# A change to a kernel

A Trainium2 kernel in raw Bass. Each change is traced through the code before it is run; then its result is given, and at the end why.

## The inputs

From the reference program:

~~~python
D_MODEL = 1024
BATCH = 1
SEQ = 512
DEPTH = 2
GRID_W = 64
CTX_LEN = 256
N_MIXERS = 2
RET_HEADS = 4
RET_QK_DIM = D_MODEL // RET_HEADS
RET_V_DIM = 2 * D_MODEL // RET_HEADS
RET_CHUNK = 128
ROPE_BASE = 10000.0
NA_HEADS = 16
NA_HEAD_DIM = D_MODEL // NA_HEADS
NA_MAX_KH = 8
NA_KW = 16
FFN_DIM = 2816
CONV_W = 3
NORM_EPS = 1e-6
kernel_name = "hybrid_retention_natten_convffn_dit"
_drawn_inputs = setup_inputs
def setup_inputs(seed: int = 0) -> dict:
    key = jax.random.key(seed)
    ks = jax.random.split(key, 24)
    f32 = jnp.float32
    n_ret = (DEPTH + 1) // 2
    n_na = DEPTH // 2
    kh = min(NA_MAX_KH, SEQ // GRID_W)
    nrm = lambda k, shape, fan_in: jax.random.normal(k, shape, f32) * fan_in ** -0.5
    hk = RET_HEADS * RET_QK_DIM
    hv = RET_HEADS * RET_V_DIM
    dlog0 = jnp.asarray(np.log(-np.log(1.0 - 2.0 ** (-5.0 - np.arange(RET_HEADS)))).astype(np.float32))
    return {
        "x": jax.random.normal(ks[0], (BATCH, SEQ, D_MODEL), f32),
        "c": jax.random.normal(ks[1], (BATCH, D_MODEL), f32),
        "ctx": jax.random.normal(ks[2], (BATCH, CTX_LEN, D_MODEL), f32),
        "c_ctx": jax.random.normal(ks[3], (D_MODEL,), f32),
        "ada_w": nrm(ks[4], (DEPTH, D_MODEL, 6 * D_MODEL), D_MODEL),
        "ada_b": 0.02 * jax.random.normal(ks[5], (DEPTH, 6 * D_MODEL), f32),
        "norm1_w": 1.0 + 0.02 * jax.random.normal(ks[6], (DEPTH, D_MODEL), f32),
        "norm2_w": 1.0 + 0.02 * jax.random.normal(ks[7], (DEPTH, D_MODEL), f32),
        "ret_w_in": nrm(ks[8], (n_ret, D_MODEL, 2 * hk + 2 * hv), D_MODEL),
        "ret_decay_fwd": dlog0[None] + 0.01 * jax.random.normal(ks[9], (n_ret, RET_HEADS), f32),
        "ret_decay_bwd": dlog0[None] + 0.01 * jax.random.normal(ks[10], (n_ret, RET_HEADS), f32),
        "ret_w_out": nrm(ks[11], (n_ret, hv, D_MODEL), hv),
        "na_w_qkv": nrm(ks[12], (n_na, D_MODEL, 3 * D_MODEL), D_MODEL),
        "na_rpb": 0.02 * jax.random.normal(ks[13], (n_na, NA_HEADS, 2 * kh - 1, 2 * NA_KW - 1), f32),
        "na_w_out": nrm(ks[14], (n_na, D_MODEL, D_MODEL), D_MODEL),
        "ffn_w_up": nrm(ks[15], (DEPTH, D_MODEL, 2 * FFN_DIM), D_MODEL),
        "ffn_conv_w": nrm(ks[16], (DEPTH, CONV_W, 2 * FFN_DIM), CONV_W),
        "ffn_conv_b": 0.02 * jax.random.normal(ks[17], (DEPTH, 2 * FFN_DIM), f32),
        "ffn_w_down": nrm(ks[18], (DEPTH, FFN_DIM, D_MODEL), FFN_DIM),
        "final_norm_w": 1.0 + 0.02 * jax.random.normal(ks[19], (D_MODEL,), f32),
    }
def setup_inputs(seed=0):
    import zlib
    import numpy as np
    out = dict(_drawn_inputs(seed))
    spreads = {}
    factors = {'norm1_w': 2.852,
     'norm2_w': 3.109,
     'na_rpb': 49.229,
     'ffn_conv_b': 3.662,
     'final_norm_w': 7.915}
    for name, (base, spread) in spreads.items():
        noise = np.random.default_rng([zlib.crc32(name.encode()), seed]).standard_normal(out[name].shape)
        drawn = base * np.exp(spread * noise) if base else spread * noise
        out[name] = __import__('jax').numpy.asarray(drawn.astype(out[name].dtype))
    for name, factor in factors.items():
        out[name] = (out[name] * factor).astype(out[name].dtype)
    return out
~~~

## The kernel

This version passes the check below. Parts that the changes do not touch are left out, as marked.

~~~python
from contextlib import ExitStack, contextmanager
import numpy as np
import concourse.bass as bass
from concourse import mybir
F32 = mybir.dt.float32
F32R = mybir.dt.float32r
ALU = mybir.AluOpType
ACT = mybir.ActivationFunctionType
P = 128
D = 1024
KC = D // P
LAT, CTX = 512, 256
TOK = LAT + CTX
ROWS, COLS = LAT // 64, 64
EPS = 1e-6
RH, RQK, RV = 4, 256, 512
VC = RV // P
TT = TOK // P
NH, ND, NKW = 16, 64, 16
NP = NH // 2
QB = 4
# ... lines 22 to 27 left out
PARTS = ((0, LAT, 0), (LAT, CTX, 1))
# ... lines 29 to 39 left out
    def up(self, k=1):
        self.n += k
        return self.now()
# ... lines 43 to 45 left out
def turns(eng, trips, steps):
    was = [(t, t.base, t.n) for t, _ in steps]
    with eng.Fori(0, trips) as i:
        for t, k in steps:
            t.base, t.n = eng.snap(i * k + t.now()), 0
        yield i
        left = [(j, t.n, k) for j, (t, k) in enumerate(steps) if t.n != k]
        assert not left, f"tallies (index, made, promised): {left}"
    for (t, base, n), (_, k) in zip(was, steps):
        t.base, t.n = base, n + trips * k
class AccLine:
    def __init__(self):
        self.full, self.taken, self.turn = Tally(), (Tally(), Tally()), 0
    def next(self, counted=True):
        i = self.turn
        self.turn = 1 - i
        full = self.full.up() if counted else None
        began = self.taken[i].began()
        before = self.taken[i].now()
        return i, full, (before if began else None), self.taken[i].up()
    def next_at(self, i):
        turn, self.turn = self.turn, i
        got = self.next()
        self.turn = turn
        return got
    def steps_at(self, tiles0, tiles1):
        return [(self.full, tiles0 + tiles1), (self.taken[0], tiles0), (self.taken[1], tiles1)]
    def steps(self, tiles, extra0=0):
        assert tiles % 2 == 0
        return [(self.full, tiles + extra0), (self.taken[0], tiles // 2 + extra0), (self.taken[1], tiles // 2)]
def backbone(nc, x_in, weights, ada_first, ada, cond_rows, small_in, bias_in, masks_in, park, out):
    ctx = ExitStack()
    with ctx:
        def sem(name):
            return ctx.enter_context(nc.semaphore(name))
        def sb(name, shape, dt=F32, stack=ctx):
            return stack.enter_context(nc.sbuf_tensor(name, shape, dt))
# ... lines 83 to 86 left out
        h_hi = sb("h_hi", [P, KC, TOK], F32R)
        h_lo = sb("h_lo", [P, KC, TOK], F32R)
# ... lines 89 to 92 left out
        mod = sb("mod", [P, 2, 48, 2])
# ... lines 94 to 97 left out
        ss = sb("ss", [P, TOK])
        S = [sb(f"scratch{i}", [P, 1024 if i == 3 else 896]) for i in range(4)]
# ... lines 100 to 133 left out
        with ExitStack() as stage:
# ... lines 135 to 137 left out
            nk_hi = sb("nk_hi", [P, 2, TOK], F32R, stage)
            nk_lo = sb("nk_lo", [P, 2, TOK], F32R, stage)
# ... lines 140 to 143 left out
            no_hi = sb("no_hi", [P, NP, LAT], F32R, stage)
            no_lo = sb("no_lo", [P, NP, LAT], F32R, stage)
            top = sb("top", [P, 2, 8], stack=stage)
        acc = [ctx.enter_context(nc.psum_tensor(f"acc{i}", [P, 2 * LAT], F32)) for i in range(2)]
        o_ps = ctx.enter_context(nc.psum_tensor("o_ps", [P, VC, LAT], F32))
        side = [o_ps[:, 2 * i:2 * i + 2, :].rearrange("p a t -> p (a t)") for i in range(2)]
        acc_full = sem("acc_full")
        acc_taken = [sem("acc_taken0"), sem("acc_taken1")]
        const_in, x_loaded, masks_loaded = sem("const_in"), sem("x_loaded"), sem("masks_loaded")
        raw_in = [sem("raw_in0"), sem("raw_in1")]
        hi_split, lo_split = sem("hi_split"), sem("lo_split")
        ada_start_in = [sem(f"ada_start_in{i}") for i in range(4)]
        rows_in, ada_in, ada_used, ada_started = sem("rows_in"), sem("ada_in"), sem("ada_used"), sem("ada_started")
        side_full, side_taken = sem("side_full"), [sem("side_taken0"), sem("side_taken1")]
        set_up = sem("set_up")
        cond_done = sem("cond_done")
        vec_step = sem("vec_step")
        sq_done, sq_added = sem("sq_done"), sem("sq_added")
        norm_t, h_hi_done, h_lo_done = sem("norm_t"), sem("h_hi_done"), sem("h_lo_done")
        dist_ready, decay_exp = sem("dist_ready"), sem("decay_exp")
        v_hi_done = sem("v_hi_done")
        rope_done, qk_hi_done = sem("rope_done"), sem("qk_hi_done")
        p_hi_done, p_lo_done, pv_done, o_taken = sem("p_hi_done"), sem("p_lo_done"), sem("pv_done"), sem("o_taken")
# ... lines 167 to 173 stand in the diff
        npv_done, no_taken = sem("npv_done"), sem("no_taken")
        q_full, q_taken = sem("q_full"), sem("q_taken")
        x_ready, x_out = sem("x_ready"), sem("x_out")
        SCORES = [(LAT + P * j, LAT, CTX, near, 384 - P * j, 4 + j) for j in range(2)]
        SCORES += [(P * j, 0, LAT, near, 384 - P * j, j) for j in range(4)]
        SCORES += [(LAT + P * j, 0, LAT, far, P - P * j, 4 + j) for j in range(2)]
        HEAD_CHUNKS = 12
        HEAD_TILES = 4 + 4 + 8 + 4
        HEAD_SIDE = 4
        block = ctx.enter_context(nc.Block())
        @block.sync
        def _(sp):
# ... lines 186 to 195 left out
            with sp.Fori(1, CHUNKS // 2) as i:
                for slot in range(2):
                    sp.wait_ge(lo_split, i * 2 + (slot - 1))
                    sp.dma_start(raw[slot][:, :], weights[bass.ds(i * 2 + slot, 1), :, :].rearrange("a p n -> p (a n)"))\
# ... lines 200 to 205 left out
        def _(pool):
# ... lines 207 to 210 left out
            with pool.Fori(1, 80) as i:
                pool.wait_ge(ada_used, i)
                pool.dma_start(ada_raw[:, :], ada[bass.ds(i, 1), :, :].rearrange("a p n -> p (a n)")).then_inc(ada_in, 16)
# ... lines 214 to 220 left out
            pool.dma_start(park, x[:, :, 0:LAT]).then_inc(parked, 16)
            rels, biases, taken = Tally(), Tally(), Tally()
            def load_rel(c, hh):
                pool.dma_start(rel[hh][:, :], bias_in[bass.ds(c * 2 + hh, 1), :, :].rearrange("a p n -> p (a n)"))\
                    .then_inc(rel_in, 16)
            def make_bias(hh):
                for m, (lo, n) in enumerate(((64, 192), (0, 256), (0, 192))):
                    nc.gpsimd.tensor_tensor(bias[hh][:, m, 0:n], rel[hh][:, lo:lo + n], masks[:, m, lo:lo + n], ALU.add)\
                        .then_inc(bias_done, 1)
# ... lines 230 to 233 left out
            pool.wait_ge(set_up, 2 + len(zeros))
            pool.wait_ge(rel_in, rels.up(32))
            make_bias(0)
            make_bias(1)
            with turns(pool, NP - 1, [(rels, 32), (biases, 6), (taken, 8)]) as c:
                pool.wait_ge(bias_done, biases.now())
                load_rel(c + 1, 0)
                load_rel(c + 1, 1)
                pool.wait_ge(rel_in, rels.up(32))
                for hh in range(2):
                    pool.wait_ge(s_taken, taken.up(4) + 1)
# ... lines 245 to 251 stand in the diff
            chunk = Tally()
            squares_added, h_split, p_split, o_left, gates_split, act_split = Tally(), Tally(), Tally(), Tally(), Tally(), Tally()
            slot, opened, value_tiles = [0], [None], {}
            def open_acc(counted=True):
                i, _, before, after = A.next(counted)
                if before is not None:
                    pe.wait_ge(acc_taken[i], before)
                opened[0] = (i, after)
                return acc[i]
            def open_side(got):
                i, _, before, after = got
                if before is not None:
                    pe.wait_ge(side_taken[i], before)
                return side[i]
            def next_chunk():
                pe.wait_ge(lo_split, chunk.up())
                i = slot[0]
                slot[0] = 1 - i
                return w_hi[i], w_lo[i]
            def product(tile, w, blocks, hi, lo, parts, ready=None):
                last = len(blocks) - 1
                for n, b in enumerate(blocks):
                    if ready is not None:
                        ready(n)
                    for m, (wt, mv) in enumerate(((w[0], hi), (w[0], lo), (w[1], hi))):
                        for c0, cn, _ in parts:
                            mm = nc.tensor.matmul(tile[:, c0:c0 + cn], wt[:, b * P:(b + 1) * P], mv[:, n, c0:c0 + cn],
                                                  start=(n == 0 and m == 0), stop=(n == last and m == 2))
                mm.then_inc(acc_full, 1)
            def project(hi, lo, parts, ready=None):
                w = next_chunk()
                product(open_acc(), w, range(KC), hi, lo, parts, ready)
# ... lines 284 to 296 left out
            def ones_tile(n, parts, on_side=False):
                pe.wait_ge(sq_added, squares_added.up(n))
# ... lines 299 to 301 left out
                mm.then_inc(side_full if on_side else acc_full, 1)
# ... lines 303 to 326 left out
            def turn_values(vc):
                i, after = value_tiles[vc]
                pe.wait_ge(acc_taken[i], after)
# ... lines 330 to 333 left out
            def scores(i):
# ... lines 335 to 340 left out
                mm.then_inc(acc_full, 1)
# ... lines 342 to 351 left out
            def head_attention():
                split_done = [A.taken[i].now() for i in range(2)]
                project(h_hi, h_lo, PARTS)
                for i in range(2):
                    pe.wait_ge(acc_taken[i], split_done[i])
# ... lines 357 to 374 left out
            def out_projection():
                pe.wait_ge(gate_lo, gates_split.up(VC))
                hi = vg_hi[:, :].rearrange("p (k t) -> p k t", k=VC)
                lo = vg_lo[:, :].rearrange("p (k t) -> p k t", k=VC)
# ... lines 379 to 401 left out
            def block_scores(i):
                hh, a = divmod(i, QB)
                pe.wait_ge(s_taken, s_left.now() + max(i, 1))
                tile = o_ps[:, 1 + i % 2, :]
                q = nq[:, hh, a * P:(a + 1) * P]
                w0, wn = WIN[a][0] * ROWS, WIN[a][1] * ROWS
                for c0, k0, n in ((0, w0, wn), (wn, LAT, CTX)):
                    for m, nk in enumerate((nk_hi, nk_lo)):
                        mm = nc.tensor.matmul(tile[:, c0:c0 + n], q, nk[:, hh, k0:k0 + n], start=(m == 0), stop=(m == 1))
                mm.then_inc(s_full, 1)
            def turn_probs(i):
                a = i % QB
                pe.wait_ge(prob_done, probs_ready.up())
                tile = open_at(0)
                for t in range(TILES[a][1] + 2):
                    mm = nc.tensor.transpose(tile[:, t * P:(t + 1) * P], prob[a][:, t * P:(t + 1) * P], ident)
                mm.then_inc(acc_full, 1)
            def pair_values(hh):
                pe.wait_ge(acc_taken[0], A.taken[0].now())
                if hh == 0:
                    pe.wait_ge(no_taken, pairs_done.now() + 1)
                for n, t in enumerate((4, 5, 0, 1, 2, 3)):
                    a0, a1 = (0, QB) if t >= 4 else (max(0, t - 1), min(QB, t + 2))
                    for m, (vt, pt) in enumerate(((nv_hi, pt_hi), (nv_hi, pt_lo), (nv_lo, pt_hi))):
                        mm = nc.tensor.matmul(o_ps[:, 0, a0 * P:a1 * P], vt[:, t, hh, :], pt[:, t, a0 * P:a1 * P],
                                              start=(hh == 0 and n == 0 and m == 0),
                                              stop=(hh == 1 and n == 5 and m == 2))
                mm.then_inc(npv_done, 1)
            LATENT = PARTS[:1]
            def open_at(i):
                _, _, before, after = A.next_at(i)
                pe.wait_ge(acc_taken[i], before)
# ... lines 434 to 444 stand in the diff
                if n1 == KC:
# ... lines 446 to 457 stand in the diff
                    mm = nc.tensor.transpose(tile[:, t * P:(t + 1) * P], S[2][:, t * P:(t + 1) * P], ident)
                mm.then_inc(acc_full, 1)
            def pair(following):
                pe.wait_ge(acc_taken[1], A.taken[1].now())
                pe.wait_ge(q_taken, q_left.now())
                block_scores(0)
                block_scores(1)
# ... lines 465 to 476 stand in the diff
                        if i < 2:
                            part(v, 4 + 2 * i, 6 + 2 * i)
# ... lines 479 to 499 stand in the diff
            head_attention()
            steps = [(chunk, 16), (squares_added, VC), (p_split, 8), (o_left, 2), (gates_split, VC)]
            with turns(pe, RH - 1, A.steps(HEAD_TILES + 8) + B.steps(HEAD_SIDE, 1) + steps):
                head_front(None, False)
                head_attention()
            out_projection()
            ones_tile(KC, PARTS)
            ffn(PARTS)
            ones_tile(KC, PARTS)
            ready = h_ready(h_split.now())
            part(values_or_keys(), 0, KC, ready)
            part(values_or_keys(), 0, KC)
            part(queries(), 0, KC)
            pe.wait_ge(set_up, 10)
            turn_pair_values()
            pair(True)
            steps = [(chunk, 6), (s_left, 16), (probs_ready, 16), (pairs_done, 2), (q_left, 2)]
            with turns(pe, (NP - 2) // 2, A.steps_at(18, 4) + steps):
                for _ in range(2):
# ... lines 519 to 526 stand in the diff
            ffn(LATENT)
            ones_tile(KC, LATENT)
        @block.scalar
        def _(act):
            A, B = AccLine(), AccLine()
            raws, slot = [Tally(), Tally()], [0]
            squares_added, normed, dists, ropes, p_split, value_steps, o_left = (Tally() for _ in range(7))
            gated_chunks, gates_split, convs, products, decays = Tally(), Tally(), Tally(), Tally(), Tally()
            def split():
                i = slot[0]
                slot[0] = 1 - i
                act.wait_ge(raw_in[i], raws[i].up(16))
                nc.scalar.activation(w_hi[i][:, :], raw[i][:, :], ACT.Copy).then_inc(hi_split, 1)
            def wait_full():
                i, full, _, after = A.next()
                act.wait_ge(acc_full, full)
                return i, acc[i]
            def wait_after():
                i, full, _, after = A.next()
                act.wait_ge(acc_full, full)
                return i, after
            def wait_side(got):
                i, full, _, _ = got
                act.wait_ge(side_full, full)
                return i, side[i]
            def squares(src, n, width):
                for k in range(n):
                    if k >= 2:
                        act.wait_ge(sq_added, squares_added.now() + k - 1)
                    nc.scalar.activation(S[k % 2][:, 0:width], src[:, k, 0:width], ACT.Square).then_inc(sq_done, 1)
                squares_added.up(n)
            def root(n, width, on_side=False):
                i, tile = wait_side(B.next_at(0)) if on_side else wait_full()
                nc.scalar.activation(ss[:, 0:width], tile[:, 0:width], ACT.Sqrt, bias=EPS, scale=1.0 / n)\
                  .then_inc((side_taken if on_side else acc_taken)[i], 1)
            def x_final():
                act.wait_ge(acc_taken[0], A.taken[0].now())
                act.wait_ge(acc_taken[1], A.taken[1].now())
            def final_square(i, after, m0, j, width):
                act.wait_ge(acc_taken[i], after)
                act.wait_ge(sq_added, squares_added.up() - 2)
                xm = x[:, bass.ds(m0 + j, 1), 0:width].rearrange("p a t -> p (a t)")
                nc.scalar.activation(S[j % 2][:, 0:width], xm, ACT.Square)\
                  .then_inc(sq_done, 1)
            def norm(layer, shift, parts, rooted=False):
# ... lines 572 to 574 left out
                for k in range(KC):
                    act.wait_ge(norm_t, normed.up())
                    for c0, cn, c in parts:
                        ins = nc.scalar.activation(h_hi[:, k, c0:c0 + cn], S[2 + k % 2][:, c0:c0 + cn], ACT.Identity,
                                                   bias=mod[:, layer, shift + k, c:c + 1])
                    ins.then_inc(h_hi_done, 1)
            def take_value(vc):
                i, tile = wait_full()
                nc.scalar.activation(vo[:, vc, :], tile[:, 0:TOK], ACT.Copy).then_inc(acc_taken[i], 1)
# ... lines 584 to 589 left out
            def key_hi(j):
                i, tile = wait_full()
                nc.scalar.activation(qk_hi[:, j, LAT:TOK], tile[:, LAT:TOK], ACT.Copy).then_inc(qk_hi_done, 1)
                split()
                act.wait_ge(rope_done, ropes.up())
                nc.scalar.activation(qk_hi[:, j, 0:LAT], S[2][:, 0:LAT], ACT.Copy).then_inc(qk_hi_done, 1)
# ... lines 596 to 623 left out
            def gate(g, i, tile):
                nc.scalar.activation(S[2 + g % 2][:, 0:TOK], tile[:, 0:TOK], ACT.Silu).then_inc(acc_taken[i], 1)
                split()
            def head_attention():
# ... lines 628 to 630 left out
                act.wait_ge(acc_taken[1 - i], queries_taken)
# ... lines 632 to 649 left out
                def gated_hi(g):
                    act.wait_ge(gate_mul, gated_chunks.up())
                    nc.scalar.activation(vg_hi[:, g * TOK:(g + 1) * TOK], vo[:, g, :], ACT.Copy).then_inc(gate_hi, 1)
# ... lines 653 to 661 left out
            def ffn(layer, parts, ends):
                width = parts[-1][0] + parts[-1][1]
                for n, size in enumerate(GROUPS):
                    with turns(act, size, A.steps(2) + [(raws[0], 16), (raws[1], 16), (convs, 2), (products, 1)]) as f:
                        nc.scalar.activation(nothing[:, :], silu_c[:, 0, 0:1], ACT.Silu)
                        for j in range(2):
# ... lines 668 to 671 left out
                            for c0, cn, c in parts:
                                ins = nc.scalar.activation(u[j][:, c0 + c + 1:c0 + c + 1 + cn], tile[:, c0:c0 + cn], ACT.Copy)
                            ins.then_inc(acc_taken[i], 1)
# ... lines 675 to 679 left out
                        nc.scalar.activation(act_hi[:, bass.ds(f, 1), 0:width].rearrange("p a t -> p (a t)"),
                                             S[3][:, 0:width], ACT.Copy).then_inc(act_hi_done, 1)
                    last = n == len(GROUPS) - 1
                    pairs = 3 if ends and last else 4
                    with turns(act, pairs, A.steps(2) + [(raws[0], 16), (raws[1], 16), (squares_added, 2 * last)]) as i:
                        for m in range(2):
                            t, after = wait_after()
# ... lines 687 to 689 left out
                    if pairs == 3:
                        for m in range(2):
                            t, after = wait_after()
# ... lines 693 to 708 left out
            steps = [(raws[0], 128), (raws[1], 128), (squares_added, VC), (dists, 1), (decays, 4), (ropes, 4), (p_split, 8)]
# ... lines 710 to 713 left out
            for c in range(OUT_SLOTS):
                for m in range(2):
                    t, after = wait_after()
                    if m:
                        split()
                    final_square(t, after, 2 * c, m, TOK)
            x_final()
            norm(0, 24, PARTS)
            ffn(0, PARTS, False)
            x_final()
            norm(1, 0, PARTS)
            maxima, values_done, q_tiles = Tally(), Tally(), Tally()
            def wait_at(i):
                _, full, _, after = A.next_at(i)
                act.wait_ge(acc_full, full)
                return i, acc[i]
            def exps(i):
                hh, a = divmod(i, QB)
                wn = WIN[a][1] * ROWS
                c0 = WIN[a][0] * ROWS - TILES[a][0] * P
# ... lines 734 to 739 left out
            def probs_hi(i):
                a = i % QB
                t, tile = wait_at(0)
                if i == 4:
                    act.wait_ge(npv_done, values_done.now() + 1)
                t0, tn = TILES[a]
                nc.scalar.activation(pt_hi[:, t0:t0 + tn, a * P:(a + 1) * P],
                                     tile[:, 0:tn * P].rearrange("p (t q) -> p t q", q=P), ACT.Copy)
                nc.scalar.activation(pt_hi[:, 4:6, a * P:(a + 1) * P],
                                     tile[:, tn * P:(tn + 2) * P].rearrange("p (t q) -> p t q", q=P), ACT.Copy)\
                  .then_inc(pt_hi_done, 1)
            def take_values():
# ... lines 752 to 764 stand in the diff
                    nc.scalar.activation(nq[0:ND, hh, :], o_ps[hh * ND:(hh + 1) * ND, 3, :], ACT.Copy, scale=ND ** -0.5)\
                      .then_inc(n_hi_done, 1)
                split()
            def take_turned_values():
                _, tile = wait_at(0)
                for hh in range(2):
                    own = slice(hh * ND, (hh + 1) * ND)
                    nc.scalar.activation(nv_hi[:, :, hh, own], tile[:, 0:TOK].rearrange("p (t v) -> p t v", v=P)[:, :, own],
                                         ACT.Copy).then_inc(n_hi_done, 1)
            def pair(c, following):
                exps(0)
                exps(1)
                for i in range(8):
                    probs_hi(i)
                    if i + 2 < 8:
# ... lines 780 to 787 stand in the diff
                nc.scalar.activation(no_hi[:, bass.ds(c, 1), :].rearrange("p a t -> p (a t)"), o_ps[:, 0, :], ACT.Copy)\
                  .then_inc(n_hi_done, 1)
# ... lines 790 to 796 stand in the diff
            act.wait_ge(parked, 16)
            pair(0, True)
            steps = [(raws[0], 48), (raws[1], 48), (maxima, 16), (values_done, 4), (q_tiles, 2)]
            with turns(act, (NP - 2) // 2, A.steps_at(18, 4) + steps) as i:
# ... lines 801 to 811 stand in the diff
            root(D, LAT)
        @block.vector
        def _(dve):
            A, B = AccLine(), AccLine()
            hi_splits, slot = Tally(), [0]
            h_split, ada_loads, own_steps, squares_made, h_hi_made, ada_made = (Tally() for _ in range(6))
            decays, v_hi_made, qk_hi_made, p_hi_made, gate_hi_made, act_hi_made = (Tally() for _ in range(6))
            silus, normed = Tally(), Tally()
            def step(ins):
                ins.then_inc(vec_step, 1)
                dve.wait_ge(vec_step, own_steps.up())
            def split():
                i = slot[0]
                slot[0] = 1 - i
                dve.wait_ge(hi_split, hi_splits.up())
                nc.vector.tensor_tensor(w_lo[i][:, :], raw[i][:, :], w_hi[i][:, :].bitcast(F32), ALU.subtract)\
                  .then_inc(lo_split, 1)
            def wait_full():
                i, full, _, after = A.next()
                dve.wait_ge(acc_full, full)
                return i, acc[i]
            def own_done():
                dve.wait_ge(acc_taken[0], A.taken[0].now())
                dve.wait_ge(acc_taken[1], A.taken[1].now())
            def add_squares(n, width):
                for k in range(n):
                    dve.wait_ge(sq_done, squares_made.up())
                    if k == 0:
                        ins = nc.vector.tensor_copy(ss[:, 0:width], S[0][:, 0:width])
                    else:
                        dve.wait_ge(sq_added, squares_made.now() - 1)
                        ins = nc.vector.tensor_tensor(ss[:, 0:width], ss[:, 0:width], S[k % 2][:, 0:width], ALU.add)
                    ins.then_inc(sq_added, 1)
            def add_square(j, width):
                dve.wait_ge(sq_done, squares_made.up())
                dve.wait_ge(sq_added, squares_made.now() - 1)
                nc.vector.tensor_tensor(ss[:, 0:width], ss[:, 0:width], S[j][:, 0:width], ALU.add).then_inc(sq_added, 1)
            def one_over(width, on_side=False):
                i, _, _, after = B.next_at(0) if on_side else A.next()
                dve.wait_ge((side_taken if on_side else acc_taken)[i], after)
                step(nc.vector.reciprocal(ss[:, 0:width], ss[:, 0:width]))
            def take_start():
                i, _, _, after = A.next(counted=False)
# ... lines 855 to 867 left out
                for at, made in products:
                    if at == 0:
                        dve.wait_ge(ada_started, 1)
                    ins = nc.vector.tensor_tensor(mod[:, 0, at:at + KC, :], made,
# ... lines 872 to 875 left out
                ins.then_inc(acc_taken[i], 1)
# ... lines 877 to 889 left out
            def norm(layer, which, shift, parts, by_column, inverted=False):
# ... lines 891 to 898 left out
                def scaled(k):
                    for c0, cn, c in parts:
# ... lines 901 to 904 left out
                        ins = nc.vector.scalar_tensor_tensor(o, a, norm_a[:, k, c:c + 1], b, ALU.mult, ALU.mult)
                    ins.then_inc(norm_t, 1)
                scaled(0)
                scaled(1)
                for k in range(KC):
                    dve.wait_ge(norm_t, normed.up())
                    dve.wait_ge(h_hi_done, h_hi_made.up())
                    for c0, cn, c in parts:
                        ins = nc.vector.scalar_tensor_tensor(h_lo[:, k, c0:c0 + cn], S[2 + k % 2][:, c0:c0 + cn],
                                                             mod[:, layer, shift + k, c:c + 1],
                                                             h_hi[:, k, c0:c0 + cn].bitcast(F32), ALU.add, ALU.subtract)
                    ins.then_inc(h_lo_done, 1)
# ... lines 917 to 1038 left out
            def ffn(layer, parts, with_ada, ends):
# ... lines 1040 to 1043 left out
                for n, size in enumerate(GROUPS):
# ... lines 1045 to 1048 left out
                    with turns(dve, size, A.steps(2) + steps) as f:
                        step(nc.vector.tensor_copy(taps[:, :], conv[:, layer, bass.ds(f + f0, 1), :].rearrange("p a c -> p (a c)")))
                        for j in range(2):
                            i, _, _, after = A.next()
# ... lines 1053 to 1059 left out
                            nc.vector.scalar_tensor_tensor(S[j][:, 0:width], u[j][:, 2:2 + width], tap(2), S[j][:, 0:width],
                                                           ALU.mult, ALU.add).then_inc(conv_done, 1)
# ... lines 1062 to 1065 left out
                        for c0, cn, c in parts:
                            ins = nc.vector.tensor_tensor(S[3][:, c0:c0 + cn], S[2][:, c0 + c:c0 + c + cn],
                                                          S[1][:, c0 + c:c0 + c + cn], ALU.mult)
                        ins.then_inc(act_mul, 1)
                        dve.wait_ge(act_hi_done, act_hi_made.up())
                        w = parts[-1][0] + parts[-1][1]
                        hi, lo = (z[:, bass.ds(f, 1), 0:w].rearrange("p a t -> p (a t)") for z in (act_hi, act_lo))
                        nc.vector.tensor_tensor(lo, S[3][:, 0:w], hi.bitcast(F32), ALU.subtract).then_inc(act_lo_done, 1)
# ... lines 1074 to 1083 left out
                    steps = [(hi_splits, 2), (ada_loads, 16 * loads), (ada_made, loads), (squares_made, 2 * last)]
# ... lines 1085 to 1102 left out
            def pads():
                for j in range(2):
                    for c in (0, LAT + 1, TOK + 2):
                        ins = nc.vector.memset(u[j][:, c:c + 1], 0.0)
                ins.then_inc(conv_done, 1)
# ... lines 1108 to 1122 left out
            steps = [(ada_loads, 128), (hi_splits, 16), (own_steps, 19), (squares_made, VC), (ada_made, 8), (decays, 4)]
# ... lines 1124 to 1129 left out
            norm(0, 2, 24, PARTS, False)
            ffn(0, PARTS, True, False)
            norm(1, 1, 0, PARTS, True)
            n_hi_made, score_tiles, exps_made, pt_hi_made, biases_made, q_tiles = (Tally() for _ in range(6))
            def wait_at(i):
                _, full, _, _ = A.next_at(i)
                dve.wait_ge(acc_full, full)
                return i, acc[i]
            def maximum(i):
                hh, a = divmod(i, QB)
                n = WIN[a][1] * ROWS + CTX
                dve.wait_ge(s_full, score_tiles.up())
                nc.vector.memset(top[:, i % 2, 5:6], 0.0)
                nc.vector.tensor_tensor_reduce(S[i % 2][:, 0:n], o_ps[:, 1 + i % 2, 0:n], bias[hh][:, MASKS[a], 0:n], 1.0, -3e38,
                                               ALU.add, ALU.max, top[:, i % 2, 0:1]).then_inc(s_taken, 1)
                dve.wait_ge(s_taken, score_tiles.now() + 1)
                nc.vector.tensor_scalar(top[:, i % 2, 1:2], top[:, i % 2, 0:1], -1.0, None, ALU.mult).then_inc(max_done, 1)
            def scale_probs(i):
                dve.wait_ge(exp_done, exps_made.up())
                step(nc.vector.tensor_tensor(top[:, i % 2, 4:5], top[:, i % 2, 2:3], top[:, i % 2, 3:4], ALU.add))
                step(nc.vector.reciprocal(top[:, i % 2, 4:5], top[:, i % 2, 4:5]))
                nc.vector.tensor_scalar(prob[i % QB][:, :], prob[i % QB][:, :], top[:, i % 2, 4:5], None, ALU.mult)\
                  .then_inc(prob_done, 1)
            def probs_lo(i):
                a = i % QB
                t, tile = wait_at(0)
                dve.wait_ge(pt_hi_done, pt_hi_made.up())
                t0, normed = TILES[a]
                for z0, zn, c0 in ((t0, normed, 0), (4, 2, normed * P)):
                    hi, lo = (z[:, z0:z0 + zn, a * P:(a + 1) * P] for z in (pt_hi, pt_lo))
# ... lines 1160 to 1174 stand in the diff
                    dve.wait_ge(n_hi_done, n_hi_made.up())
                    ins = nc.vector.scalar_tensor_tensor(nq[ND:P, hh, :], o_ps[hh * ND:(hh + 1) * ND, 3, :], ND ** -0.5,
                                                         nq[0:ND, hh, :].bitcast(F32), ALU.mult, ALU.subtract)
                ins.then_inc(q_taken, 1)
                split()
            def take_turned_values():
                t, tile = wait_at(0)
                dve.wait_ge(n_hi_done, n_hi_made.up(2))
                for hh in range(2):
                    own = slice(hh * ND, (hh + 1) * ND)
                    ins = nc.vector.tensor_tensor(nv_lo[:, :, hh, own], tile[:, 0:TOK].rearrange("p (t v) -> p t v", v=P)[:, :, own],
                                                  nv_hi[:, :, hh, own].bitcast(F32), ALU.subtract)
                ins.then_inc(acc_taken[t], 1)
            def pair(c, following):
                dve.wait_ge(bias_done, biases_made.up(6))
                maximum(0)
                maximum(1)
                scale_probs(0)
                for i in range(8):
                    if i + 2 < 8:
                        maximum(i + 2)
                    if i + 1 < 8:
                        scale_probs(i + 1)
                    probs_lo(i)
                    if following:
                        if i == 1:
# ... lines 1201 to 1210 stand in the diff
                hi, lo = (z[:, bass.ds(c, 1), :].rearrange("p a t -> p (a t)") for z in (no_hi, no_lo))
                nc.vector.tensor_tensor(lo, o_ps[:, 0, :], hi.bitcast(F32), ALU.subtract).then_inc(no_taken, 1)
                if following:
                    take_turned_values()
            nc.vector.memset(top[:, 0, 5:6], 0.0).then_inc(s_taken, 1)
# ... lines 1216 to 1223 stand in the diff
            pair(0, True)
            steps = [(hi_splits, 6), (own_steps, 32), (n_hi_made, 18), (score_tiles, 16), (exps_made, 16)]
            steps += [(pt_hi_made, 16), (biases_made, 12), (q_tiles, 2)]
            with turns(dve, (NP - 2) // 2, A.steps_at(18, 4) + steps) as i:
# ... lines 1228 to 1243 stand in the diff
            norm(1, 3, 24, PARTS[:1], False)
            ffn(1, PARTS[:1], False, True)
            own_done()
            one_over(LAT)
            for k in range(KC):
                step(nc.vector.tensor_tensor(x[:, k, 0:LAT], x[:, k, 0:LAT], ss[:, 0:LAT], ALU.mult))
                nc.vector.tensor_scalar(x[:, k, 0:LAT], x[:, k, 0:LAT], norm_w[:, 4, k:k + 1], None, ALU.mult)\
                  .then_inc(x_ready, 1)
def tiled(w):
    *lead, k, m = w.shape
    n = len(lead)
# ... lines 1255 to 1332 left out
def kernel(**inputs):
# ... lines 1334 to 1346 left out
    parts = {
# ... lines 1348 to 1360 left out
    park = nc.dram_tensor("park_dram", (P, KC, LAT), F32, kind="Internal").ap()
# ... lines 1362 to 1366 left out
~~~

## The check

Each version is built for the chip and then run in the instruction-level simulator with its race detector on. The run must end, and the outputs must be finite and agree with the reference within bounds. A version can fail by a data race, a semaphore race, a deadlock, NaN or inf, wrong values, a read of memory that it has not written, or a refusal by the build. The simulator fills memory that was never written with NaN and refuses most reads of bytes that still belong to an earlier tile. The race detector takes semaphore waits and drains, with what follows from them, as order. Queue order serves between TensorE's matmuls and transposes, except in the row-tile case below; on another engine it does not order a compute instruction's write after an earlier compute instruction's read, whatever the distance. It also counts as data races, when nothing orders them, two engines on one PSUM bank and 32-partition quadrant, reads included; two matmuls from different row tiles of one tiling mode into one bank and quadrant; and two Pool instructions in which different Q7 cores both read or both write the same 16 partitions, the cores being counted from each operand's start partition. A wait on an engine's compute instruction covers its earlier compute instructions. Most reads of SBUF or PSUM bytes last written under another tensor's name are refused, padding included.

## Change 1, to the kernel above

~~~diff
--- before.py
+++ after.py
@@ -167,7 +167,8 @@
         gate_mul, gate_hi, gate_lo = sem("gate_mul"), sem("gate_hi"), sem("gate_lo")
         conv_done, silu_done, act_mul = sem("conv_done"), sem("silu_done"), sem("act_mul")
         act_hi_done, act_lo_done = sem("act_hi_done"), sem("act_lo_done")
-        rel_in, bias_done, parked, x_back = sem("rel_in"), sem("bias_done"), sem("parked"), sem("x_back")
+        rel_in, bias_done, parked = sem("rel_in"), sem("bias_done"), sem("parked")
+        x_back = [sem("x_back0"), sem("x_back1")]
         n_hi_done = sem("n_hi_done")
         s_full, s_taken, max_done, exp_done = sem("s_full"), sem("s_taken"), sem("max_done"), sem("exp_done")
         prob_done, pt_hi_done = sem("prob_done"), sem("pt_hi_done")
@@ -245,7 +246,8 @@
                     make_bias(hh)
             pool.wait_ge(npv_done, 2 * NP)
             pool.wait_ge(parked, 16)
-            pool.dma_start(x[:, :, 0:LAT], park).then_inc(x_back, 16)
+            pool.dma_start(x[:, 0:2, 0:LAT], park[:, 0:2, :]).then_inc(x_back[0], 16)
+            pool.dma_start(x[:, 2:KC, 0:LAT], park[:, 2:KC, :]).then_inc(x_back[1], 16)
         @block.tensor
         def _(pe):
             A, B = AccLine(), AccLine()
@@ -434,11 +436,11 @@
                 opened[0] = (i, after)
                 return acc[i]
             def part(job, n0, n1, ready=None):
-                tile, w, parts, done = job
+                tile, w, parts, done, hi, lo = job
                 for n in range(n0, n1):
                     if ready is not None:
                         ready(n)
-                    for m, (wt, mv) in enumerate(((w[0], h_hi), (w[0], h_lo), (w[1], h_hi))):
+                    for m, (wt, mv) in enumerate(((w[0], hi), (w[0], lo), (w[1], hi))):
                         for c0, cn, _ in parts:
                             mm = nc.tensor.matmul(tile[:, c0:c0 + cn], wt[:, n * P:(n + 1) * P], mv[:, n, c0:c0 + cn],
                                                   start=(n == 0 and m == 0), stop=(n == KC - 1 and m == 2))
@@ -446,12 +448,18 @@
                     mm.then_inc(done, 1)
             def values_or_keys():
                 w = next_chunk()
-                return open_at(1), w, PARTS, acc_full
+                return open_at(1), w, PARTS, acc_full, h_hi, h_lo
             def queries():
                 if q_left.began():
                     pe.wait_ge(q_taken, q_left.now())
                 q_left.up()
-                return o_ps[:, 3, :], next_chunk(), LATENT, q_full
+                return o_ps[:, 3, :], next_chunk(), LATENT, q_full, h_hi, h_lo
+            def outputs(m):
+                w = next_chunk()
+                _, _, before, _ = A.next_at(1)
+                if m == 0:
+                    pe.wait_ge(acc_taken[1], before)
+                return acc[1][:, m * LAT:(m + 1) * LAT], w, LATENT, acc_full, no_hi, no_lo
             def turn_pair_values():
                 tile = open_at(0)
                 for t in range(TT):
@@ -465,12 +473,13 @@
                 if following:
                     v = values_or_keys()
                     part(v, 0, 4)
+                else:
+                    y0 = outputs(0)
+                    part(y0, 0, 4)
                 for i in range(8):
                     if i + 2 < 8:
                         block_scores(i + 2)
                     if i == 4:
-                        if following:
-                            part(k, 3, 5)
                         pair_values(0)
                     turn_probs(i)
                     if following:
@@ -479,21 +488,34 @@
                         elif i == 2:
                             k = values_or_keys()
                             part(k, 0, 2)
-                        elif i == 3:
-                            part(k, 2, 3)
-                        elif i == 5:
-                            part(k, 5, 6)
+                        elif i < 6:
+                            part(k, 2 * (i - 2), 2 * (i - 1))
                         elif i == 6:
-                            part(k, 6, 8)
                             q = queries()
-                            part(q, 0, 4)
-                        elif i == 7:
-                            part(q, 4, 8)
+                            part(q, 0, 3)
+                        else:
+                            part(q, 3, 8)
+                    else:
+                        if i == 0:
+                            part(y0, 4, 6)
+                        elif i == 1:
+                            pe.wait_ge(no_taken, NP)
+                            part(y0, 6, 7)
+                            y1 = outputs(1)
+                            part(y1, 0, 1)
+                        elif i < 4:
+                            part(y1, 2 * i - 3, 2 * i - 1)
+                        elif i < 6:
+                            part(y1, i + 1, i + 2)
                 pair_values(1)
                 s_left.up(8)
                 pairs_done.up()
                 if following:
                     turn_pair_values()
+                else:
+                    pe.wait_ge(no_taken, NP + 1)
+                    part(y0, 7, 8)
+                    part(y1, 7, 8)
             pe.wait_ge(cond_done, 1)
             start_ada()
             head_front(0, True)
@@ -519,8 +541,7 @@
                     pair(True)
             pair(False)
             h_split.up(KC)
-            pe.wait_ge(no_taken, NP + 1)
-            with turns(pe, 4, A.steps(2) + [(chunk, 2)]):
+            with turns(pe, 3, A.steps(2) + [(chunk, 2)]):
                 for _ in range(2):
                     project(no_hi, no_lo, LATENT)
             ones_tile(KC, LATENT)
@@ -752,13 +773,14 @@
                 _, tile = wait_at(1)
                 nc.scalar.activation(S[2][:, 0:TOK], tile[:, 0:TOK], ACT.Copy).then_inc(acc_taken[1], 1)
                 split()
-            def take_keys():
-                _, tile = wait_at(1)
-                for hh in range(2):
-                    for half in range(2):
-                        nc.scalar.activation(nk_hi[half * ND:(half + 1) * ND, hh, :], tile[hh * ND:(hh + 1) * ND, 0:TOK],
-                                             ACT.Copy).then_inc(n_hi_done, 1)
-                split()
+            def take_keys(hh, full):
+                if hh == 0:
+                    act.wait_ge(acc_full, full)
+                for half in range(2):
+                    nc.scalar.activation(nk_hi[half * ND:(half + 1) * ND, hh, :], acc[1][hh * ND:(hh + 1) * ND, 0:TOK],
+                                         ACT.Copy).then_inc(n_hi_done, 1)
+                if hh == 1:
+                    split()
             def take_queries():
                 act.wait_ge(q_full, q_tiles.up())
                 for hh in range(2):
@@ -780,8 +802,10 @@
                         exps(i + 2)
                     if following and i == 1:
                         take_values()
-                    if following and i == 6:
-                        take_keys()
+                    if following and i == 5:
+                        _, keys_full, _, _ = A.next_at(1)
+                    if following and i >= 6:
+                        take_keys(i - 6, keys_full)
                 if following:
                     take_queries()
                 act.wait_ge(npv_done, values_done.up(2))
@@ -790,7 +814,9 @@
                 if following:
                     take_turned_values()
             take_values()
-            take_keys()
+            _, keys_full, _, _ = A.next_at(1)
+            take_keys(0, keys_full)
+            take_keys(1, keys_full)
             take_queries()
             act.wait_ge(set_up, 10)
             take_turned_values()
@@ -801,11 +827,16 @@
                 for j in range(2):
                     pair(2 * i + (1 + j), True)
             pair(NP - 1, False)
-            with turns(act, 4, A.steps(2) + [(raws[0], 16), (raws[1], 16), (squares_added, 2)]) as i:
+            for m in range(2):
+                _, full, _, after = A.next_at(1)
+                act.wait_ge(acc_full, full)
+                split()
+                final_square(1, after, 0, m, LAT)
+            with turns(act, 3, A.steps(2) + [(raws[0], 16), (raws[1], 16), (squares_added, 2)]) as i:
                 for m in range(2):
                     t, after = wait_after()
                     split()
-                    final_square(t, after, 2 * i, m, LAT)
+                    final_square(t, after, 2 * i + 2, m, LAT)
             x_final()
             norm(1, 24, PARTS[:1])
             ffn(1, PARTS[:1], True)
@@ -1160,15 +1191,17 @@
                     ins = nc.vector.tensor_tensor(lo, tile[:, c0:c0 + zn * P].rearrange("p (t q) -> p t q", q=P),
                                                   hi.bitcast(F32), ALU.subtract)
                 ins.then_inc(acc_taken[t], 1)
-            def take_keys():
-                t, tile = wait_at(1)
-                for hh in range(2):
-                    dve.wait_ge(n_hi_done, n_hi_made.up(2))
-                    for half in range(2):
-                        own = slice(half * ND, (half + 1) * ND)
-                        ins = nc.vector.tensor_tensor(nk_lo[own, hh, :], tile[hh * ND:(hh + 1) * ND, 0:TOK],
-                                                      nk_hi[own, hh, :].bitcast(F32), ALU.subtract)
-                ins.then_inc(acc_taken[t], 1)
+            def take_keys(hh, full):
+                if hh == 0:
+                    dve.wait_ge(acc_full, full)
+                dve.wait_ge(n_hi_done, n_hi_made.up(2))
+                for half in range(2):
+                    own = slice(half * ND, (half + 1) * ND)
+                    ins = nc.vector.tensor_tensor(nk_lo[own, hh, :], acc[1][hh * ND:(hh + 1) * ND, 0:TOK],
+                                                  nk_hi[own, hh, :].bitcast(F32), ALU.subtract)
+                if hh == 1:
+                    ins.then_inc(acc_taken[1], 1)
+                    split()
             def take_queries():
                 dve.wait_ge(q_full, q_tiles.up())
                 for hh in range(2):
@@ -1201,10 +1234,10 @@
                             A.next_at(1)
                         if i == 2:
                             split()
-                        if i == 6:
-                            take_keys()
-                        if i == 7:
-                            split()
+                        if i == 5:
+                            _, keys_full, _, _ = A.next_at(1)
+                        if i >= 6:
+                            take_keys(i - 6, keys_full)
                 if following:
                     take_queries()
                 dve.wait_ge(n_hi_done, n_hi_made.up(1))
@@ -1216,8 +1249,9 @@
             nc.vector.memset(top[:, 1, 5:6], 0.0).then_inc(no_taken, 1)
             wait_at(1)
             split()
-            take_keys()
-            split()
+            _, keys_full, _, _ = A.next_at(1)
+            take_keys(0, keys_full)
+            take_keys(1, keys_full)
             take_queries()
             dve.wait_ge(set_up, 10)
             take_turned_values()
@@ -1228,16 +1262,24 @@
                 for j in range(2):
                     pair(2 * i + (1 + j), True)
             pair(NP - 1, False)
-            dve.wait_ge(x_back, 16)
             step(nc.vector.memset(ss[:, :], 0.0))
-            with turns(dve, 4, A.steps(2) + [(hi_splits, 2), (squares_made, 2)]) as i:
+            def add_output(i, j, tile):
+                ins_x = x[:, bass.ds(2 * i + j, 1), 0:LAT].rearrange("p a (r c) -> p c (a r)", c=COLS)
+                return nc.vector.scalar_tensor_tensor(
+                    ins_x, tile.rearrange("p (c r) -> p c r", r=ROWS),
+                    mod[:, 1, bass.ds(2 * i + (16 + j), 1), 0:1].rearrange("p a c -> p (a c)"), ins_x, ALU.mult, ALU.add)
+            dve.wait_ge(x_back[0], 16)
+            for m in range(2):
+                _, full, _, _ = A.next_at(1)
+                dve.wait_ge(acc_full, full)
+                add_output(0, m, acc[1][:, m * LAT:(m + 1) * LAT]).then_inc(acc_taken[1], 1)
+                split()
+                add_square(m, LAT)
+            dve.wait_ge(x_back[1], 16)
+            with turns(dve, 3, A.steps(2) + [(hi_splits, 2), (squares_made, 2)]) as i:
                 for m in range(2):
                     t, tile = wait_full()
-                    xv = x[:, bass.ds(2 * i + m, 1), 0:LAT].rearrange("p a (r c) -> p c (a r)", c=COLS)
-                    nc.vector.scalar_tensor_tensor(
-                        xv, tile[:, 0:LAT].rearrange("p (c r) -> p c r", r=ROWS),
-                        mod[:, 1, bass.ds(2 * i + (16 + m), 1), 0:1].rearrange("p a c -> p (a c)"), xv,
-                        ALU.mult, ALU.add).then_inc(acc_taken[t], 1)
+                    add_output(i + 1, m, tile[:, 0:LAT]).then_inc(acc_taken[t], 1)
                     split()
                     add_square(m, LAT)
             pads()
~~~

### Trace

1. The diff, hunk by hunk.
 - `x_back` becomes two semaphores. The Pool reload of `x` is split into slices 0:2 and 2:KC.
 - `part` takes `hi, lo` from a six-field job. `values_or_keys` and `queries` return six fields. New `outputs(m)` uses `acc[1]` columns `m*LAT:(m+1)*LAT`.
 - PE `pair`: the key projection is respaced, and the last pair now does output tiles y0 and y1. The PE loop falls to 3 trips and its `no_taken` wait moves.
 - ACT and DVE: `take_keys` is split by head across i=6 and 7. Two output tiles are taken before loops of 3 trips.

2. Reload. `park` is (P, KC, LAT), so `park[:, 0:2, :]` and `x[:, 0:2, 0:LAT]` agree in shape, as do 2:KC. Each DMA has its own semaphore and is waited to the full 16, which the Trainium skill's DMA page requires. DVE waits `x_back[0]` before touching x[0] and x[1], and `x_back[1]` before the loop, whose indices are 2*(i+1)+m = 2..7. ACT reads x only after the `acc_taken` of the tile's own slot, which DVE raises after its write. Both DMAs still stand behind `npv_done >= 16` and `parked`.

3. Key projection in a following pair. Blocks: i=2 (0,2), i=3 (2,4), i=4 (4,6), i=5 (6,8). All 8 are covered once. Queries: (0,3), (3,8). The keys' `acc_full` increment now comes after `turn_probs(5)` and before `turn_probs(6)`. Do the consumers count likewise? ACT calls `A.next_at(1)` at i=5, after `probs_hi(5)`; DVE does so after `probs_lo(5)`. With F the count at pair start, probs 0,1 are F+1, F+2, values F+3, probs 2..5 are F+4..F+7, keys F+8, and probs 6 is F+9 on all three engines. The later wait in `take_keys(0, keys_full)` asks for F+8, already passed, and is harmless.

4. Could new keys overwrite `nk_hi` while scores still read it? `block_scores(7)` is issued at i=5, ahead of `part(k, 6, 8)`. The keys' increment comes from a later matmul, and matmuls complete in program order (the Trainium skill, TensorE page). Both writers wait for F+8 or more, so all eight score blocks are finished. The next pair's reads follow `pe.wait_ge(acc_taken[1], A.taken[1].now())`, raised by DVE only in the hh==1 call.

5. `n_hi_done` counts: ACT raises 2 in `take_keys(0)` and 2 in `take_keys(1)`, with only `pt_hi_done` work between. DVE does `up(2)` in each call, so per pair it is still 2+2 for keys. For hh=0 DVE reads partitions 0:64 of `acc[1]` after ACT finished them; ACT may then be reading 64:128, other quadrants. At hh=1 DVE again waits for both ACT copies. No bank and quadrant is shared.

6. Splits. ACT splits after values, keys and queries, each after the full wait of the tile that used that slot. The keys' split moves to i=7. Is a needed chunk late? Queries use the chunk split after `take_values`, i=1 on ACT and i=2 on DVE, so PE at i=6 has it. The chunk split at i=7 is first wanted in the next pair. DVE at i=7 waits `hi_split`, which ACT raises at its own i=7. No cycle appears: `probs_hi(7)` needs `prob_done` from `scale_probs(7)`, issued by DVE at i=6.

7. Chunks in the last pair. Two chunks stand ahead of consumption: after pair 6, the split following keys serves y0 and the one following queries serves y1. Both `next_chunk` waits are therefore met without progress in pair 7. The slots differ, and ACT refills y0's slot only after y0's `acc_full`.

8. PSUM of y0 and y1. `acc[1]` is 1024 fp32, 4 KiB, two banks. y0 takes the first bank, y1 the second. Their groups are interleaved, each with its own `start`; the clearing covers one bank only (the Trainium skill, PSUM page). `outputs(0)` waits `acc_taken[1]` for the keys of pair 7, whose 768 columns touched both banks; `outputs(1)` needs no more, because its bank has had no later user. DVE may read y0's bank while PE writes y1's: different banks.

9. Is `no_hi/no_lo` written before each block read? `no_taken` starts with one memset increment. In pair 6, `pair_values(0)` waited for 6+1 = 7, meaning pairs 0..5. So `part(y0, 0, 4)` and `(4, 6)` read n=0..5, which are ready. At i=1 `no_taken >= 8` adds pair 6, then y0 reads n=6 and y1 reads n=0. y1 continues: i=2 (1,3), i=3 (3,5), i=4 (5,6), i=5 (6,7). After `no_taken >= 9` both read n=7. Each has eight blocks. DVE's `no_lo` write follows ACT's `no_hi` write through `n_hi_done`.

10. Could the wait for 8 at i=1 hang? DVE raises it at the end of pair 6, before `take_turned_values`, whose PE work precedes pair 7. The wait for 9 follows `pair_values(1)`, whose `npv_done` releases ACT and then DVE. Neither depends on y0 or y1.

11. Tallies of `acc_full` in pair 7: eight probs, then y0, then y1, since both final blocks follow all turns. Consumers take eight `next_at(0)`, then two `next_at(1)`. `next_at` keeps `turn`, and the remaining loops make six tiles, two a trip, so parity holds. `acc_taken[1]` gets two DVE increments; ACT waits before+1 and before+2 for the right writes, and PE's loop waits for both before reusing `acc[1]`. Chunks, `raws` and `hi_splits` total as before: 2+6 chunks.

12. Squares. `step(memset(ss))` still precedes `add_square(0)`. ACT's `squares_added.up() - 2` and DVE's `squares_made.now() - 1` are the old sequence continued: two outside, two per trip. ACT writes S[0] only after DVE's `add_output`, which follows the whole last pair and its `exp_done` waits. Indices: `mod` 16+m, then 2*(i+1)+16+m up to 23; x up to 7. `final_square` uses 0+m, then 2*i+2+m. The form `(c + 1) * 2 + hh` shows such expressions are taken. Operands are one PSUM input, one SBUF input and a [P,1] scalar, legal for VectorE.

13. The remaining entry: outside any pair, ACT and DVE both take `keys_full` after values and call both halves, giving 4 increments against two waits of `up(2)`, and each splits once. The first projections pass six-field jobs. The steps promised, `A.steps_at(18, 4)` and `n_hi_made` 18, match 16+2 and 4 tiles, and 4+2+2+1 per pair.

14. Weighing: no fault stands. The riskiest new access is PE reading `no_hi/no_lo` while the last pair is still producing; it is closed by `pe.wait_ge(no_taken, NP)` and `NP + 1`, together with pair 6's own wait for 7. Left-out aliases of `x` storage cannot be inspected, but the reload keeps its `npv_done` guard. The forecast is a pass.

Verdict before the run: it passes the check (chance of passing: 88 in 100).

### Result

The version passed the check. It also gave the right result on a Trainium2 chip.

## Why change 1 passed

A near version failed with a semaphore race:

~~~text
SemaphoreRace: DVE (I-8826) waits for semaphore $149 x_back >= 16, which can be met by Pool (I-194) (incremented it to 16) and also by Pool (I-197) (incremented it to 64): on hardware the wait may pass after either.
~~~

From that version to this one:

~~~diff
--- before.py
+++ after.py
@@ -168,5 +168,6 @@
         conv_done, silu_done, act_mul = sem("conv_done"), sem("silu_done"), sem("act_mul")
         act_hi_done, act_lo_done = sem("act_hi_done"), sem("act_lo_done")
-        rel_in, bias_done, parked, x_back = sem("rel_in"), sem("bias_done"), sem("parked"), sem("x_back")
+        rel_in, bias_done, parked = sem("rel_in"), sem("bias_done"), sem("parked")
+        x_back = [sem("x_back0"), sem("x_back1")]
         n_hi_done = sem("n_hi_done")
         s_full, s_taken, max_done, exp_done = sem("s_full"), sem("s_taken"), sem("max_done"), sem("exp_done")
@@ -246,6 +247,6 @@
             pool.wait_ge(npv_done, 2 * NP)
             pool.wait_ge(parked, 16)
-            for k in range(0, KC, 2):
-                pool.dma_start(x[:, k:k + 2, 0:LAT], park[:, k:k + 2, :]).then_inc(x_back, 16)
+            pool.dma_start(x[:, 0:2, 0:LAT], park[:, 0:2, :]).then_inc(x_back[0], 16)
+            pool.dma_start(x[:, 2:KC, 0:LAT], park[:, 2:KC, :]).then_inc(x_back[1], 16)
         @block.tensor
         def _(pe):
@@ -1268,5 +1269,5 @@
                     ins_x, tile.rearrange("p (c r) -> p c r", r=ROWS),
                     mod[:, 1, bass.ds(2 * i + (16 + j), 1), 0:1].rearrange("p a c -> p (a c)"), ins_x, ALU.mult, ALU.add)
-            dve.wait_ge(x_back, 16)
+            dve.wait_ge(x_back[0], 16)
             for m in range(2):
                 _, full, _, _ = A.next_at(1)
@@ -1275,5 +1276,5 @@
                 split()
                 add_square(m, LAT)
-            dve.wait_ge(x_back, 64)
+            dve.wait_ge(x_back[1], 16)
             with turns(dve, 3, A.steps(2) + [(hi_splits, 2), (squares_made, 2)]) as i:
                 for m in range(2):
~~~

The easiest place to break was the reload of `x`, now read in two stages. DVE needs blocks 0 and 1 for the early output tiles and blocks 2 to 7 for the loop. This version gives each transfer its own semaphore: `x[:, 0:2, 0:LAT]` raises `x_back[0]` and `x[:, 2:KC, 0:LAT]` raises `x_back[1]`. Each receives one increment of 16, so `dve.wait_ge(x_back[0], 16)` can be met only by the transfer whose bytes are read next.

The near version issued four DMAs without waits between them, all on one `x_back`. The message says DVE's wait for 16 could be met by I-194, which brought it to 16, or by I-197, which brought it to 64. The later wait for 64 was the full total; the wait for 16 was the fault. The Trainium skill's DMA page states the rule: a DMA's engines finish independently, so DMAs in flight that share a semaphore can fill the count before the first has landed.

The early matmuls are also guarded. Pair 6's wait for `no_taken` 7 covers blocks 0 to 5, `pe.wait_ge(no_taken, NP)` covers block 6, and `NP + 1` covers block 7. The interleaved groups y0 and y1 lie in separate PSUM banks.

The trace in hindsight. The forecast was right. Step 2 decided the point that the near version shows: one semaphore for each transfer, each waited to 16. It did not spell out what a shared count would do, and step 14 ranked the `no_hi/no_lo` reads as riskier. Steps 3, 8, 9 and 11 recount correctly: keys at F+8, two banks, `no_taken` 7, 8 and 9, ten `acc_full` increments in the last pair. Step 12 misquotes "`(c + 1) * 2 + hh`": the code prints `c * 2 + hh` and passes `c + 1` to `load_rel`. Storage that `x` may share rested on left-out lines. The pass settles that doubt for the simulator, and the chip run gave right values.

To carry over. When one DMA is cut into pieces so that a consumer can start early, check that each partial wait is on a semaphore no other piece can raise, unless that piece's increment is ordered after the wait or after the increments that the wait counts; on a semaphore shared without such order only the wait for the total of all pieces is sound.
